# A change to a kernel

A Trainium2 kernel in raw Bass. Each change is traced through the code before it is run; then its result is given, and at the end why.

## The inputs

From the reference program:

~~~python
D_MODEL = 1024
BATCH = 1
SEQ = 512
DEPTH = 1
DEC_BATCH = 1
DEC_SEQ = 64
PAST_LEN = 512
CHUNK = 64
MIX_WIDTH = D_MODEL
R_WIDTH = MIX_WIDTH // 2
R_HEAD = 64
R_HEADS = R_WIDTH // R_HEAD
DECAY_LORA = 64
AAA_LORA = 64
GATE_LORA = 128
R_PROJ = 3 * R_WIDTH + DECAY_LORA + AAA_LORA + GATE_LORA
R_GN_EPS = R_HEAD * 1e-5
M_WIDTH = MIX_WIDTH - R_WIDTH
M_HEADDIM = 64
M_HEADS = M_WIDTH // M_HEADDIM
M_GROUPS = 2
M_STATE = 64
CONV_W = 4
CONV_DIM = M_WIDTH + 2 * M_GROUPS * M_STATE
M_PROJ = M_WIDTH + CONV_DIM + M_HEADS
IN_PROJ = R_PROJ + M_PROJ
N_KEYS = 128
N_EXPERTS = N_KEYS * N_KEYS
P_HEADS = 8
P_QDIM = 256
P_TOPK = 16
PEER_BLOCK = 256
NORM_EPS = 1e-6
kernel_name = 'hymba_rwkv7_mamba2_peer_stream_step'
~~~

The reference program's inputs, by name, type and shape:

~~~text
x_prompt: float32 [1, 512, 1024]
x_sample: float32 [1, 64, 1024]
state_rwkv_shift: float32 [1, 1, 1792]
state_rwkv_wkv: float32 [1, 1, 8, 64, 64]
state_mamba_conv: float32 [1, 1, 3, 768]
state_mamba_ssm: float32 [1, 1, 8, 64, 64]
norm1_w: float32 [1, 1024]
w_in: float32 [1, 1024, 3080]
rwkv_mu: float32 [1, 1792]
rwkv_w0: float32 [1, 512]
rwkv_w2: float32 [1, 64, 512]
rwkv_a0: float32 [1, 512]
rwkv_a2: float32 [1, 64, 512]
rwkv_g2: float32 [1, 128, 512]
rwkv_k_k: float32 [1, 512]
rwkv_k_a: float32 [1, 512]
rwkv_r_k: float32 [1, 8, 64]
rwkv_ln_w: float32 [1, 512]
rwkv_ln_b: float32 [1, 512]
mamba_conv_w: float32 [1, 4, 768]
mamba_conv_b: float32 [1, 768]
mamba_dt_bias: float32 [1, 8]
mamba_A_log: float32 [1, 8]
mamba_D: float32 [1, 8]
mamba_norm_w: float32 [1, 512]
w_out: float32 [1, 1024, 1024]
norm2_w: float32 [1, 1024]
peer_w_q: float32 [1, 1024, 2048]
peer_sub_keys: float32 [1, 2, 128, 128]
peer_u: float32 [1, 16384, 1024]
peer_v: float32 [1, 16384, 1024]
final_norm_w: float32 [1024]
~~~

## The kernel

This version passes the check below. Parts that the changes do not touch are left out, as marked.

~~~python
from contextlib import ExitStack
import numpy as np
import concourse.bass as bass
from concourse import mybir
F32 = mybir.dt.float32
F32R = mybir.dt.float32r
U32 = mybir.dt.uint32
ALU = mybir.AluOpType
ACT = mybir.ActivationFunctionType
AX_X = mybir.AxisListType.X
P = 128
D_MODEL = 1024
# ... lines 13 to 15 left out
HALF = TOK // 2
# ... lines 17 to 19 left out
HEADS = 8
HD = 64
# ... lines 22 to 24 left out
RT = R_PROJ // P
XT_ = CONV_DIM // P
# ... lines 27 to 30 left out
TOPK = 16
# ... lines 32 to 38 left out
TILES = [(0, P, 0, 0), (P, P, P, P), (2 * P, P, 2 * P, 2 * P), (3 * P, P, 3 * P, 3 * P),
         (SEQ, DEC_SEQ, SEQ + 1, SEQ + CONV_W - 1)]
NT = len(TILES)
# ... lines 42 to 44 left out
TB = 32
# ... lines 46 to 50 left out
C_ID, C_ONE, C_TRI, C_REV, C_DINC, C_DEXC = (P * n for n in range(6))
C_MS, C_LT0, C_LEV = (P * n for n in range(6, 9))
# ... lines 53 to 75 left out
def bc(ap, axis, shape):
    return ap.unsqueeze(axis).broadcast_to(shape)
def three_products(pe, out, ah, al, bh, bl, first, last):
    pe.matmul(out, ah, bh, start=first, stop=False)
    pe.matmul(out, ah, bl, start=False, stop=False)
    return pe.matmul(out, al, bh, start=False, stop=last)
class Acts:
    def __init__(self, core, ctx, name, x=None):
# ... lines 84 to 86 left out
class Core:
    def __init__(self, nc, ctx, a):
# ... lines 89 to 95 left out
        self.chains = {name: Chain(self.sem(name + "_chain")) for name in ("pe", "act", "pool", "dve")}
    def sb(self, name, shape, dt=F32, ctx=None):
        return (ctx or self.ctx).enter_context(self.nc.sbuf_tensor(name, shape, dt))
    def sem(self, name):
        return self.ctx.enter_context(self.nc.semaphore(name))
    def bank(self, n):
        return self.psum[:, n % 8, :]
class Chain:
    def __init__(self, sem):
        self.sem, self.n = sem, 0
    def on(self, eng):
        self.eng = eng
        return self
# ... lines 109 to 112 left out
class Gemm:
    def __init__(self, core, ctx, name, acts, count, dram, banks=(0, 1, 2, 3)):
        self.acts = acts
        self.core, self.count, self.dram, self.banks = core, count, dram, banks
# ... lines 117 to 137 left out
    def multiply(self, pe, c, ready=None):
# ... lines 139 to 144 left out
        for half, dt in order:
            if ready is not None and half == 0:
                pe.wait_ge(ready[0], ready[1] + dt + 1)
            cols, w = slice(half * HALF, (half + 1) * HALF), slice(dt * P, (dt + 1) * P)
# ... lines 149 to 153 left out
class Norm:
    def __init__(self, core, ctx, name, acts, which, halves, bank, sq=None):
        self.acts = acts
        self.core, self.which, self.halves, self.b = core, which, halves, bank
# ... lines 158 to 165 left out
        core, ctx, name = self.core, self.ctx, self.name
# ... lines 167 to 192 left out
    def dve(self, dve):
        dve.wait_ge(self.summed, self.b8 + DT)
        for half in range(2):
            cols = slice(half * HALF, (half + 1) * HALF)
            dve.tensor_scalar(self.mean[:, cols], self.core.psum[:, self.b + half, 0:HALF],
                              1.0 / D_MODEL, NORM_EPS, ALU.mult, ALU.add).then_inc(self.meaned, 1)
# ... lines 199 to 212 left out
class MixParams:
# ... lines 214 to 220 left out
    def load(self, sp, a):
        for dst, src in ((self.cst[:, :], a["consts"]), (self.rows[:, :, :], a["rows"]),
                         (self.heads_row[:, :], a["mamba_D"]), (self.w2[:, :], a["w2"]), (self.g2[:, :], a["g2"])):
            sp.dma_start(dst, src).then_inc(self.loaded, 16)
def project_in(core, following):
    nc, a = core.nc, core.a
    with ExitStack() as ctx:
# ... lines 228 to 247 left out
        zeroed = core.sem("pads_zeroed")
# ... lines 249 to 256 left out
        with nc.Block() as block:
            @block.sync
            def _(sp):
# ... lines 260 to 269 left out
                for c in range(NCT - 1):
# ... lines 271 to 274 left out
                    if c < RT:
                        sp.wait_ge(mixed, c + 1)
                        dst = a["pm"][:, c, :]
                    elif c < RT + XT_:
                        sp.wait_ge(silued, c - RT + 1)
                        dst = a["xbc"][:, c - RT, :]
                    else:
                        sp.wait_ge(gemm.taken, c + 1)
                        dst = a["z"][:, c - RT - XT_, :]
                    sp.dma_start(dst, out[:, c % 3, 0:dst.shape[1]]).then_inc(sent[c % 3], 16)
# ... lines 285 to 294 left out
            def _(pool):
                pool.memset(pr[:, :, 0:1], 0.0).then_inc(zeroed, 1)
                pool.memset(px[:, :, 0:CONV_W - 1], 0.0).then_inc(zeroed, 1)
# ... lines 298 to 306 left out
            def _(act):
# ... lines 308 to 314 left out
                act.wait_ge(zeroed, 2)
# ... lines 316 to 363 left out
            def _(dve):
# ... lines 365 to 368 left out
                dve.wait_ge(zeroed, 2)
                for c in range(RT):
# ... lines 371 to 376 left out
                    dve.scalar_tensor_tensor(out=out[:, c % 3, 0:RWIN], in0=tmp[:, 0, 0:RWIN], scalar=mu[:, c:c + 1],
                                             in1=row[:, 1:], op0=ALU.mult, op1=ALU.add).then_inc(mixed, 1)
                    dve.wait_ge(mixed, c + 1)
                for x in range(XT_):
# ... lines 381 to 391 left out
                    dve.scalar_tensor_tensor(out=tmp[:, 1, :], in0=row[:, 3:3 + XWIN], scalar=cw[:, x, 3:4],
                                             in1=tmp[:, 0, :], op0=ALU.mult, op1=ALU.add).then_inc(conved, 1)
# ... lines 394 to 400 left out
def tile_parts():
    parts = [(name, 0) for name in ("A1", "A2", "A2b", "A3", "A4", "A5")]
    between = {1: ("C1", "Y1", "A1"), 2: ("C2", "A2", "Y2", "A2b"), 3: ("C3", "A3", "Y3"), 4: ("A4", "C4"), 5: ("A5",)}
    for i in range(NT):
        parts.append(("B1", i))
        for n in range(1, last_level(i) + 1):
            parts.append((f"L{n}", i))
            for name in between.get(n, ()):
                j = i + {"A": 1, "Y": 0, "C": -1}[name[0]]
                if 0 <= j < NT:
                    parts.append((name, j))
        parts.append(("B5", i))
    return parts + [(f"C{n}", NT - 1) for n in range(1, 5)]
def last_level(i):
    return LEVELS - 1 if TILES[i][1] == P else LEVELS - 2
def mixer_jobs():
    jobs = []
    for part, i in tile_parts():
        one = {
            "A1": [("k", "act"), ("w", "dve"), ("a", "dve"), ("r", "act"), ("v", "act"), ("g", "act"),
                   ("mb", "act"), ("mx", "act"), ("mz", "act")],
# ... lines 422 to 432 stand in the diff
            n = int(part[1])
            one = [(f"q{n}{e}", "dve") for e in range(2)]
            for e in range(2):
                one += [(f"x{n}{e}", "act")] * (n < last_level(i)) + [(f"t{n}{e}", "act")]
            one += {1: [("yo0", "dve"), ("yo1", "dve")], 2: [("yd", "dve")], 3: [("st", "dve")]}.get(n, [])
        jobs += [(name, i, taker) for name, taker in one]
    return jobs
class Banks:
    def __init__(self, core, jobs):
        self.core = core
# ... lines 443 to 449 left out
    def start(self, pe, name, i):
        n = self.number[name, i]
        if n >= 8:
            pe.wait_ge(*self.order[n - 8])
        return self.core.bank(n)
    def finish(self, ins):
        ins.then_inc(self.done, 1)
# ... lines 457 to 460 left out
    def took(self, ins, name, i):
        ins.then_inc(self.order[self.number[name, i]][0], 1)
    def wait_taken(self, eng, name, i):
        eng.wait_ge(*self.order[self.number[name, i]])
def mix(core, params, om):
    nc, a = core.nc, core.a
    with ExitStack() as ctx:
        def sb(name, *shape, dt=F32):
            return core.sb(name, list(shape), dt, ctx)
        cst, rows, heads_row, w2, g2 = params.cst, params.rows, params.heads_row, params.w2, params.g2
        kt, rt = (sb(n, P, HEADS, HD) for n in ("k_tok", "r_tok"))
        vt2, gt3 = sb("v_tok", P, 2, HEADS, HD), sb("g_tok", P, 3, HEADS, HD)
        wa = sb("wa_sigmoid", P, 2, R_WIDTH)
        einc, eneg, eexc = (sb(n, P, HEADS, HD) for n in ("e_inc", "e_neg", "e_exc"))
        dec2 = sb("decay_cols", P, 2, 4, 2)
        kk, km = sb("kk", P, HEADS, HD), sb("k_mod", P, HEADS, HD)
        bh2, kh2 = (sb(n, P, 2, R_WIDTH) for n in ("b_hat", "k_hat"))
        ah, rh = (sb(n, P, R_WIDTH) for n in ("a_hat", "r_hat"))
        bT, kT, aT, rT = (sb(n, P, 4, P) for n in ("b_hatT", "k_hatT", "a_hatT", "r_hatT"))
# ... lines 480 to 490 stand in the diff
        mbt2 = sb("mb_tok", P, 2, P + 2 * HEADS)
        dab = sb("dA_rows", P, HEADS, P)
        cb = sb("cb_masked", P, 2, P)
        csv = sb("cs_cols", P, 2, HEADS)
        ecs2 = sb("cs_exp", P, 2, 2, HEADS)
        hdec2 = sb("h_decay", P, 2, 4)
        seg2 = sb("segments", P, 2, HEADS, P)
        xdt2, xw2 = sb("xdt", P, 2, HEADS, HD), sb("xw", P, 2, HEADS, HD)
        ht = sb("ssm_states", P, 5, 4, HD)
        ym, t2 = sb("y_mamba", P, HEADS, HD), sb("tmp_c", P, HEADS, HD)
        t5 = sb("state_tmp", P, 4, HD)
        msmall = sb("msmall", P, 4, HEADS)
# ... lines 503 to 508 left out
        zeroed = core.sem("states_zeroed")
        tanhs = core.sem("wa_sigmoids")
        states = core.sem("states_ready")
# ... lines 512 to 518 stand in the diff
        l_rdy = core.sem("weights_ready")
        cse = core.sem("cs_exps")
        xdt_rdy = core.sem("xdt_ready")
        rk_rdy = core.sem("rkT_ready")
# ... lines 523 to 535 left out
        frm = [0, 1, 0, 1, 3]
        def b_over(eng, i):
            b.wait_taken(eng, "s", i)
            b.wait_taken(eng, "om", i)
            eng.wait_ge(states, i + 1)
            eng.wait_ge(bonus_v, i + 1)
        def a_over(eng, i):
            eng.wait_ge(hats, 4 * (i + 1))
# ... lines 544 to 570 left out
        with nc.Block() as block:
            @block.sync
            def _(sp):
                def load(i):
                    tok, T, rc, xc = TILES[i]
                    for dst, src in ((pm_in[:, i % 2, :, 0:T], a["pm"][:, :, rc:rc + T]),
# ... lines 577 to 579 left out
                        sp.dma_start(dst, src).then_inc(rows_in[i % 2], 16)
                load(0)
                sp.dma_start(st[:, 3, :, :], a["wkv_in"]).then_inc(par_in, 16)
                sp.dma_start(ht[:, 3, :, :], a["ssm_in"]).then_inc(par_in, 16)
                load(1)
                for i, (tok, T, rc, xc) in enumerate(TILES):
                    b_over(sp, i)
                    if i + 2 < NT:
                        load(i + 2)
                sp.dma_start(a["wkv_out"][:, 0], st[:, 2, :, :]).then_inc(stored, 16)
                sp.dma_start(a["ssm_out"][:, 0], ht[:, 2, :, :]).then_inc(stored, 16)
                sp.dma_start(a["wkv_out"][:, 1], st[:, 4, :, :]).then_inc(stored, 16)
                sp.dma_start(a["ssm_out"][:, 1], ht[:, 4, :, :]).then_inc(stored, 16)
                sp.wait_ge(stored, 64)
# ... lines 594 to 605 stand in the diff
                    o = b.start(pe, name, i)
                    for n, src in enumerate(srcs):
                        ins = pe.transpose(o[0:T, n * P:n * P + src.shape[0]], src,
                                           ident[0:src.shape[0], 0:src.shape[0]])
                    b.finish(ins)
                def four(name, i, T, lhs, rhs):
                    o = b.start(pe, name, i)
                    for q in range(4):
                        ins = pe.matmul(o[0:T, q * T:(q + 1) * T], lhs(q), rhs(q), start=True, stop=True)
                    b.finish(ins)
                def a1(i, tok, T, rc, xc):
# ... lines 617 to 621 left out
                    for name, lhs, rhs in (("w", pmi[0:HD, RT - 2], w2[0:HD, :]), ("a", pmi[HD:P, RT - 2], w2[HD:P, :])):
                        o = b.start(pe, name, i)
                        b.finish(pe.matmul(o[0:T, :], lhs, rhs, start=True, stop=True))
# ... lines 625 to 634 left out
                def a2(i, tok, T, rc, xc):
# ... lines 636 to 649 left out
                    pe.matmul(o[0:T, 0:8], cst[0:T, C_TRI:C_TRI + T], da, start=True, stop=True)
                    pe.matmul(o[0:T, 8:16], cst[0:T, C_REV:C_REV + T], da, start=True, stop=True)
                    b.finish(pe.matmul(o[:, 16:24], core.ones[0:T, :], da, start=True, stop=True))
                    for g in range(2):
                        o = b.start(pe, f"cb{g}", i)
                        gs = slice(g * HD, (g + 1) * HD)
                        b.finish(pe.matmul(o[0:T, 0:T], xbi[gs, 4], xbi[gs, 5], start=True, stop=True))
                def a4(i, tok, T, rc, xc):
                    pe.wait_ge(dab_rdy, i + 1)
                    for g in range(2):
                        four(f"cst{g}", i, T, lambda h: dab[0:T, 4 * g + h, 0:T], lambda h: cst[0:T, C_TRI:C_TRI + T])
                def b1(i, tok, T, rc, xc):
                    b_fence(pe, i)
                    for n, (name, src) in enumerate((("bT", bh2[:, i % 2]), ("kT", kh2[:, i % 2]), ("aT", ah), ("rT", rh))):
                        pe.wait_ge(hats, 4 * i + n + 1)
                        o = b.start(pe, name, i)
                        for q in range(4):
# ... lines 667 to 684 stand in the diff
                        xbi = xbc_in[:, i % 2, :, 0:T]
                        for e in range(2):
                            if n == 1:
# ... lines 688 to 691 left out
                            four(f"q{n}{e}", i, T, lambda q: mT[0:T, e, q, 0:T], lambda q: xx[0:T, e, q, 0:T])
                        for e in range(2):
# ... lines 694 to 696 left out
                            if n < last:
                                four(f"x{n}{e}", i, T, lambda q: xt[0:T, e, q, 0:T], lambda q: pq[0:T, e, q, 0:T])
                            four(f"t{n}{e}", i, T, lambda q: pq[0:T, e, q, 0:T], lambda q: xt[0:T, e, q, 0:T])
                        if n == 1:
                            if i not in (0, 4):
                                b.wait_taken(pe, "st", i - 1)
                            for g in range(2):
                                gs = slice(g * HD, (g + 1) * HD)
                                o = b.start(pe, f"yo{g}", i)
                                b.finish(pe.matmul(o[0:T, 0:4 * HD], xbi[gs, 5], ht[gs, frm[i], :, :],
                                                   start=True, stop=True))
                        if n == 2:
# ... lines 709 to 711 left out
                            for h in range(HEADS):
                                ins = pe.matmul(o[0:T, h * HD:(h + 1) * HD], seg2[0:T, i % 2, h, 0:T],
                                                xdt2[0:T, i % 2, h, :], start=True, stop=True)
                            b.finish(ins)
                        if n == 3:
                            o = b.start(pe, "st", i)
                            for g in range(2):
                                gs = slice(g * HD, (g + 1) * HD)
                                ins = pe.matmul(o[gs, 0:4 * HD], mbt2[0:T, i % 2, gs], xw2[0:T, i % 2, 4 * g:4 * g + 4, :],
                                                start=True, stop=True)
                            b.finish(ins)
                    return run
# ... lines 724 to 772 stand in the diff
                    for q in range(4):
                        ins = pe.transpose(o[:, q * T:(q + 1) * T], flat[0:T, q * P:(q + 1) * P], ident[0:T, 0:T])
                    b.finish(ins)
                def c4(i, tok, T, rc, xc):
                    pe.wait_ge(or_rdy, i + 1)
                    outs("or", i, T, os_)
                run_parts({"A1": a1, "A2": a2, "A4": a4, "B1": b1, "B5": b5, "C4": c4,
                           **{f"L{n}": level(n) for n in range(1, LEVELS)}})
            @block.scalar
            def _(act):
                act.wait_ge(par_in, 7 * 16)
                def take(name, i, dst, cols, func=ACT.Copy, **kw):
                    src = b.get(act, name, i)[0:dst.shape[0], 0:cols]
                    if len(dst.shape) == 3:
                        src = src.rearrange("p (h d) -> p h d", d=dst.shape[2])
                    b.took(act.activation(dst, src, func, **kw), name, i)
                def a1(i, tok, T, rc, xc):
                    a_fence(act, i)
                    vt, gt, mxt, mzt, mbt = vt2[:, i % 2], gt3[:, i % 3], mxt2[:, i % 2], mzt2[:, i % 2], mbt2[:, i % 2]
# ... lines 792 to 823 left out
                def b1(i, tok, T, rc, xc):
                    b_fence(act, i)
                    for name, dst in (("bT", bT), ("kT", kT), ("aT", aT), ("rT", rT)):
                        take(name, i, dst[:, :, 0:T], 4 * T)
                    for e in range(2):
                        take(f"rk{e}", i, rk[0:T, e, :, 0:T], 4 * T)
                def level(n):
                    def run(i, tok, T, rc, xc):
                        for e in range(2):
                            if n < last_level(i):
                                take(f"x{n}{e}", i, xx[0:T, e, :, 0:T], 4 * T)
                            take(f"t{n}{e}", i, xt[0:T, e, :, 0:T], 4 * T)
                        if n == 4:
                            act.wait_ge(mnorm_in, i + 1)
# ... lines 838 to 850 stand in the diff
                def c4(i, tok, T, rc, xc):
                    take("or", i, om[:, 0:4, tok:tok + T], 4 * T)
                run_parts({"A1": a1, "A2": a2, "A4": a4, "B1": b1, "B5": b5, "C2": c2, "C4": c4,
                           **{f"L{n}": level(n) for n in range(1, LEVELS)}})
            @block.gpsimd
# ... lines 856 to 861 stand in the diff
                def row(n, T):
                    return rows[0:T, n, :].rearrange("p (h d) -> p h d", d=HD)
                def per_head(ap, T):
                    return bc(ap, 2, [T, HEADS, HD])
                def a1(i, tok, T, rc, xc):
                    a_fence(pool, i)
                    b.wait_taken(pool, "k", i)
                    link(TT(kk[0:T], kt[0:T], row(2, T), ALU.mult))
                    TT(t0[0:T], kk[0:T], kk[0:T], ALU.mult).then_inc(ksq, 1)
                def a2(i, tok, T, rc, xc):
                    b.wait_taken(pool, "mb", i)
                    pool.tensor_copy(dab[0:T, :, 0:T], bc(mbt2[0:T, i % 2, P + 8:P + 16], 2, [T, HEADS, T])).then_inc(dab_rdy, 1)
                    b.wait_taken(pool, "mx", i)
                    TT(xdt2[0:T, i % 2], mxt2[0:T, i % 2], per_head(mbt2[0:T, i % 2, P:P + 8], T), ALU.mult).then_inc(xdt_rdy, 1)
                def a3(i, tok, T, rc, xc):
                    pool.wait_ge(kmod, i + 1)
                    b.wait_taken(pool, "r", i)
                    link(TT(t1[0:T], rt[0:T], km[0:T], ALU.mult))
                    TT(t1[0:T], t1[0:T], row(4, T), ALU.mult).then_inc(bonus, 1)
                    pool.wait_ge(cse, 3 * (i + 1))
                    pool.wait_ge(xdt_rdy, 2 * i + 1)
                    TT(xw2[0:T, i % 2], xdt2[0:T, i % 2], per_head(ecs2[0:T, i % 2, 1, :], T), ALU.mult).then_inc(xdt_rdy, 1)
                def b1(i, tok, T, rc, xc):
                    b_fence(pool, i)
                    for e in range(2):
                        b.wait_taken(pool, f"m{e}", i)
                        x = xx[0:T, e, :, 0:T]
                        TT(x, x, bc(core.ident[0:T, 0:T], 1, [T, 4, T]), ALU.add).then_inc(x_rdy, 1)
                    for e in range(2):
                        b.wait_taken(pool, f"rk{e}", i)
                        x = rk[0:T, e, :, 0:T]
                        TT(x, x, bc(cst[0:T, C_TRI:C_TRI + T], 1, [T, 4, T]), ALU.mult).then_inc(rk_rdy, 1)
                def l1(i, tok, T, rc, xc):
                    TT(t2[0:T], mxt2[0:T, i % 2], per_head(heads_row[0:T, :], T), ALU.mult).then_inc(skip, 1)
                def y2(i, tok, T, rc, xc):
# ... lines 897 to 899 left out
                    link(TT(ym[0:T], ym[0:T], t2[0:T], ALU.add))
                    link(TT(ym[0:T], ym[0:T], mzt2[0:T, i % 2], ALU.mult))
                    TT(t2[0:T], ym[0:T], ym[0:T], ALU.mult).then_inc(ysq, 1)
                def l5(i, tok, T, rc, xc):
                    pool.wait_ge(yinv, i + 1)
                    yg = ym[0:T].rearrange("p (g h) d -> p g (h d)", g=2)
                    link(TT(yg, yg, bc(msmall[0:T, 1, 0:2], 2, [T, 2, 4 * HD]), ALU.mult))
                    TT(ym[0:T], ym[0:T], row(7, T), ALU.mult).then_inc(om_rdy, 1)
                def b5(i, tok, T, rc, xc):
# ... lines 909 to 911 left out
                    TT(t4[0:T], vt2[0:T, i % 2], per_head(bonus2[0:T, i % 2, :], T), ALU.mult).then_inc(bonus_v, 1)
                def c3(i, tok, T, rc, xc):
                    if i < NT - 1:
                        scale_outputs(pool, link, i, T)
                run_parts({"A1": a1, "A2": a2, "A3": a3, "B1": b1, "L1": l1, "Y2": y2, "L5": l5, "B5": b5, "C3": c3})
            @block.vector
# ... lines 918 to 924 stand in the diff
                def h3(ap):
                    return ap.rearrange("p (h d) -> p h d", d=HD)
                def per_head(ap, T):
                    return bc(ap, 2, [T, HEADS, HD])
                def mask4(c, T):
                    return bc(cst[0:T, c:c + T], 1, [T, 4, T])
                def q4(o, T):
                    return o[0:T, 0:4 * T].rearrange("p (q t) -> p q t", t=T)
                def a1(i, tok, T, rc, xc):
                    a_fence(dve, i)
                    for n, name in enumerate(("w", "a")):
                        o = b.get(dve, name, i)[0:T, :]
                        b.took(TT(wa[0:T, n, :], o, rows[0:T, n, :], ALU.add), name, i)
                def a2(i, tok, T, rc, xc):
                    dve.wait_ge(ksq, i + 1)
                    dve.tensor_reduce(small[0:T, 0, :], t0[0:T], AX_X, ALU.add).then_inc(knorm_in, 1)
# ... lines 941 to 943 left out
                    link(STT(out=t0[0:T], in0=h3(wa[0:T, 1, :]), scalar=1.0, in1=row(3, T), op0=ALU.subtract, op1=ALU.mult))
                    STT(out=km[0:T], in0=t0[0:T], scalar=1.0, in1=kt[0:T], op0=ALU.add, op1=ALU.mult).then_inc(kmod, 1)
# ... lines 946 to 953 left out
                def a3(i, tok, T, rc, xc):
# ... lines 955 to 960 left out
                    TT(h3(bh2[0:T, i % 2, :]), t0[0:T], eneg[0:T], ALU.mult).then_inc(hats, 1)
                    TT(h3(kh2[0:T, i % 2, :]), km[0:T], eneg[0:T], ALU.mult).then_inc(hats, 1)
                def a4(i, tok, T, rc, xc):
                    b.wait_taken(dve, "cs", i)
                    for g in range(2):
# ... lines 966 to 969 left out
                        b.took(ins, f"cst{g}", i)
                    dve.wait_ge(bonus, i + 1)
                    dve.tensor_reduce(bonus2[0:T, i % 2, :], t1[0:T], AX_X, ALU.add).then_inc(bonus_sum, 1)
                def a5(i, tok, T, rc, xc):
                    b.wait_taken(dve, "dec", i)
                    b.wait_taken(dve, "r", i)
                    if i:
                        b.wait_taken(dve, "rT", i - 1)
                    STT(out=h3(ah[0:T, :]), in0=kk[0:T], scalar=-1.0, in1=eexc[0:T], op0=ALU.mult, op1=ALU.mult).then_inc(hats, 1)
                    TT(h3(rh[0:T, :]), rt[0:T], einc[0:T], ALU.mult).then_inc(hats, 1)
                    for g in range(2):
                        dve.wait_ge(seg_exp, 2 * i + g + 1)
                        b.wait_taken(dve, f"cb{g}", i)
                        sg = seg2[0:T, i % 2, 4 * g:4 * g + 4, 0:T]
# ... lines 984 to 990 stand in the diff
                    one = bc(core.ident[0:T, 0:T], 1, [T, 4, T])
                    for e in range(2):
                        masked("ab", e, mT, C_MS)
                    for e in range(2):
                        masked("m", e, xx, C_LEV)
                    b.wait_taken(dve, "ab1", i)
# ... lines 997 to 1005 stand in the diff
                            o = q4(b.get(dve, f"q{n}{e}", i), T)
                            b.took(TT(pq[0:T, e, :, 0:T], o, mask4(C_LEV + n * P, T), ALU.mult), f"q{n}{e}", i)
                        if n == 4:
                            dve.wait_ge(ysq, i + 1)
                            link(dve.tensor_reduce(msmall[0:T, 1, 0:2],
                                                   t2[0:T].rearrange("p (g h) d -> p g (h d)", g=2), AX_X, ALU.add))
                            TS(msmall[0:T, 2, 0:2], msmall[0:T, 1, 0:2], 1.0 / 256, NORM_EPS, ALU.mult,
                               ALU.add).then_inc(mnorm_in, 1)
# ... lines 1014 to 1017 left out
                def y1(i, tok, T, rc, xc):
                    for g in range(2):
                        o = b.get(dve, f"yo{g}", i)[0:T, 0:4 * HD]
                        b.took(TT(ym[0:T, 4 * g:4 * g + 4, :], h3(o),
                                  bc(ecs2[0:T, i % 2, 0, 4 * g:4 * g + 4], 2, [T, 4, HD]), ALU.mult), f"yo{g}", i)
                def y2(i, tok, T, rc, xc):
                    o = b.get(dve, "yd", i)[0:T, :]
                    b.wait_taken(dve, "yo1", i)
                    b.took(TT(ym[0:T], h3(o), ym[0:T], ALU.add), "yd", i)
                def y3(i, tok, T, rc, xc):
                    link(TT(t5[:], ht[:, frm[i]], bc(hdec2[:, i % 2, :], 2, [P, 4, HD]), ALU.mult))
                    o = b.get(dve, "st", i)[:, 0:4 * HD]
                    b.took(TT(ht[:, into[i]], h3(o), t5[:], ALU.add), "st", i)
# ... lines 1031 to 1041 stand in the diff
                    link(TS(small_b[0:T, 1, :], small_b[0:T, 0, :], 1.0 / HD, None, ALU.mult))
                    link(TT(os_[0:T], os_[0:T], per_head(small_b[0:T, 1, :], T), ALU.subtract))
                    link(TT(t1[0:T], os_[0:T], os_[0:T], ALU.mult))
                    link(dve.tensor_reduce(small_b[0:T, 2, :], t1[0:T], AX_X, ALU.add))
                    TS(small_b[0:T, 4, :], small_b[0:T, 2, :], 1.0 / HD, GN_EPS, ALU.mult, ALU.add).then_inc(gnorm_in, 1)
                def c3(i, tok, T, rc, xc):
                    dve.wait_ge(gnorm, i + 1)
                    dve.reciprocal(small_b[0:T, 6, :], small_b[0:T, 5, :]).then_inc(ginv, 1)
                    if i == NT - 1:
                        scale_outputs(dve, link, i, T)
                run_parts({"A1": a1, "A2": a2, "A2b": a2b, "A3": a3, "A4": a4, "A5": a5, "Y1": y1, "Y2": y2, "Y3": y3, "B1": b1, "B5": b5, "C1": c1, "C3": c3,
                           **{f"L{n}": level(n) for n in range(1, LEVELS)}})
def project_out(core, acts, norm, following):
    nc, a = core.nc, core.a
    with ExitStack() as ctx:
        gemm = Gemm(core, ctx, "wout", acts, DT, a["w_out"])
        om = acts.x
        x_in = [core.sem(f"res_in{n}") for n in range(4)]
        high, low, added = core.sem("o_high"), core.sem("o_low"), core.sem("res_added")
        with nc.Block() as block:
# ... lines 1062 to 1085 left out
            def _(act):
                for dt in range(DT):
                    if dt == 2:
                        gemm.split_high(act, 0)
                    act.activation(acts.hi[:, dt, :], om[:, dt, :], ACT.Copy).then_inc(high, 1)
# ... lines 1091 to 1117 left out
def route(core, norm, gemm, jobs, sel, numbers):
    nc, a = core.nc, core.a
    with ExitStack() as ctx:
        def sb(name, *shape, dt=F32):
            return core.sb(name, list(shape), dt, ctx)
# ... lines 1123 to 1132 left out
        sc = sb("scores", P, 2, NT, N_KEYS)
# ... lines 1134 to 1142 left out
        rk = sb("pick_rank", P, 2, NT, TOPK, dt=U32)
# ... lines 1144 to 1148 left out
        ranked, zeroed = core.sem("ranked"), core.sem("scores_zeroed")
# ... lines 1150 to 1152 left out
        with nc.Block() as block:
# ... lines 1154 to 1173 left out
            def _(pool):
                pool.memset(sc[:, :, NT - 1, :], 0.0).then_inc(zeroed, 1)
                def match_keys(h, side):
                    pool.wait_ge(matched, 2 * h + side + 1)
                    e4 = match[:, side].rearrange("p n (a b) -> p n a b", a=TOPK)
                    pool.tensor_tensor(e4, e4, bc(idf[:, h % 2, side], 2, [P, NT, TOPK, TOPK]), ALU.mult).then_inc(keyed, 1)
# ... lines 1180 to 1184 left out
            def _(pe):
                def scores(c):
                    pe.wait_ge(gemm.taken, job_of_q[c] + 1)
                    if c >= 2:
                        pe.wait_ge(s_taken, c - 1)
                    for n, (tok, T, _, _) in enumerate(TILES):
                        bank = core.bank(4 + 2 * (c % 2) + n // 4)
                        ins = pe.matmul(bank[0:T, (n % 4) * P:(n % 4 + 1) * P], qT[:, c % 2, tok:tok + T],
                                        keys[:, c % 2, :], start=True, stop=True)
                    ins.then_inc(s_done, 1)
# ... lines 1195 to 1208 left out
            def _(act):
                def take_scores(c):
                    act.wait_ge(s_done, c + 1)
                    act.wait_ge(zeroed, 1)
# ... lines 1213 to 1247 left out
            def _(dve):
# ... lines 1249 to 1267 left out
                def finish_picks(h):
                    hs = slice(h * TOPK, (h + 1) * TOPK)
                    for side in range(2):
                        dve.wait_ge(keyed, 2 * h + side + 1)
                        e4 = match[:, side].rearrange("p n (a b) -> p n a b", a=TOPK)
                        dve.tensor_reduce(picks[:, :, side, hs], e4, AX_X, ALU.add).then_inc(picked, 1)
# ... lines 1274 to 1324 left out
def spread_gates(core, acts, u, sel, iota):
    nc, a = core.nc, core.a
    with ExitStack() as ctx:
# ... lines 1328 to 1351 left out
        with nc.Block() as block:
            @block.sync
            def _(sp):
# ... lines 1355 to 1359 left out
                def send_gates(it, b):
                    sp.wait_ge(staged, it * PER + (8 * (b + 1) + BANKS))
                    dst = a["gates"][:, :, bass.ds(it * (2 * TB) + b * TB, TB), :].rearrange("g p t j -> p g (t j)")
                    sp.dma_start(dst, stage[:, b].rearrange("p g t j -> p g (t j)")).then_inc(sent[b], 16)
# ... lines 1364 to 1394 left out
            def _(pe):
                pe.sem_inc(hid_done, 4)
                with pe.Fori(0, steps) as it:
                    for g in range(PER):
# ... lines 1399 to 1405 left out
                        if g in AFTER:
# ... lines 1407 to 1409 left out
                            cols = slice(half * HALF, (half + 1) * HALF)
# ... lines 1411 to 1463 left out
def experts(core, acts, u, following):
    nc, a = core.nc, core.a
    with ExitStack() as ctx:
        def sb(name, *shape, dt=F32):
            return core.sb(name, list(shape), dt, ctx)
# ... lines 1469 to 1488 left out
        def groups(whole, loaded, before=None, after=None):
# ... lines 1490 to 1538 left out
        def hidden(pe, g):
            for jj in range(JJ):
# ... lines 1541 to 1543 left out
                for half in range(2):
                    o = core.psum[:, 2 * (jj % 2) + half, 0:HALF]
                    cols = slice(half * HALF, (half + 1) * HALF)
# ... lines 1547 to 1551 left out
        def out(pe, g, par):
            for k in range(OUTS):
# ... lines 1554 to 1558 left out
                for jj in range(JJ):
# ... lines 1560 to 1562 left out
                    cols = slice(half * HALF, (half + 1) * HALF)
# ... lines 1564 to 1620 left out
        def add_out(dve, g, q):
            for k in range(4 * q, 4 * q + 4):
                x = acts.x[:, k // 2, (k % 2) * HALF:(k % 2 + 1) * HALF]
                dve.wait_ge(out_done, g * OUTS + k + 1 + O2)
                dve.tensor_tensor(x, core.psum[:, 4 + k % 4, 0:HALF], x, ALU.add).then_inc(out_added, 1)
# ... lines 1626 to 1661 left out
def finish(core, norm):
    nc, a = core.nc, core.a
    stored = core.sem("y_stored")
    norm.make_room()
    with nc.Block() as block:
        @block.sync
        def _(sp):
            for dt in range(DT):
                sp.wait_ge(norm.scaled, norm.b9 + dt + 2)
                sp.dma_start(a["y"][:, dt, :], norm.y[:, dt, :]).then_inc(stored, 16)
            sp.wait_ge(stored, 16 * DT)
        @block.scalar
        def _(act):
            norm.act_root(act)
        @block.vector
        def _(dve):
            norm.dve(dve)
def build(nc, a):
    with ExitStack() as ctx:
        core = Core(nc, ctx, a)
# ... lines 1682 to 1769 left out
~~~

## The check

Each version is built for the chip and then run in the instruction-level simulator with its race detector on. The run must end, and the outputs must be finite and agree with the reference within bounds. A version can fail by a data race, a semaphore race, a deadlock, NaN or inf, wrong values, a read of memory that it has not written, or a refusal by the build. The simulator fills memory that was never written with NaN and refuses most reads of bytes that still belong to an earlier tile. The race detector takes semaphore waits and drains, with what follows from them, as order. Queue order serves between TensorE's matmuls and transposes, except in the row-tile case below; on another engine it does not order a compute instruction's write after an earlier compute instruction's read, whatever the distance. It also counts as data races, when nothing orders them, two engines on one PSUM bank and 32-partition quadrant, reads included; two matmuls from different row tiles of one tiling mode into one bank and quadrant; and two Pool instructions in which different Q7 cores both read or both write the same 16 partitions, the cores being counted from each operand's start partition. A wait on an engine's compute instruction covers its earlier compute instructions. Most reads of SBUF or PSUM bytes last written under another tensor's name are refused, padding included.

## Change 1, to the kernel above

~~~diff
--- before.py
+++ after.py
@@ -422,11 +422,9 @@
             "A2": [("cinc", "act"), ("cexc", "act"), ("dec", "act"), ("cs", "dve"), ("cb0", "dve"), ("cb1", "dve")],
             "A4": [("cst0", "dve"), ("cst1", "dve")],
             "B1": [("bT", "act"), ("kT", "act"), ("aT", "act"), ("rT", "act")]
-                  + [(f"{name}{e}", "dve") for name in ("ab", "m") for e in range(2)]
-                  + [(f"{name}{e}", "dve") for e in range(2) for name in ("ak", "rb")]
+                  + [(f"{name}{e}", "dve") for name in ("ab", "m", "ak", "rb") for e in range(2)]
                   + [("rk0", "act"), ("rk1", "act")],
-            "B5": [("y0", "act"), ("y1", "act"), ("om", "act"), ("u0", "act"), ("u1", "act"), ("o0", "act"),
-                   ("o1", "act"), ("s", "dve")],
+            "B5": [("y", "act"), ("om", "act"), ("u", "act"), ("o", "act"), ("s", "dve")],
             "C4": [("or", "act")],
         }.get(part, [])
         if part[0] == "L":
@@ -480,11 +478,12 @@
         mT, ak, rb, rk = (sb(n, P, 2, 4, P) for n in ("mT", "akT", "rbT", "rkT"))
         xx, xt = sb("inv", P, 2, 4, P), sb("invT", P, 2, 4, P)
         pq = sb("level", P, 2, 4, P)
-        s0m = sb("s_mid", P, 4, HD)
+        s0d = sb("s_mid_pairs", P, 4, 2, HD)
         st = sb("wkv_states", P, 5, 4, HD)
-        ys, us = sb("y_sol", P, 2, 4, HD), sb("u_sol", P, 2, 4, HD)
+        us = sb("u_sol", P, HEADS, HD)
         os_ = sb("o_tok", P, HEADS, HD)
         t0, t1, t4 = (sb(n, P, HEADS, HD) for n in ("tmp_a", "bonus_prod", "bonus_v"))
+        ys = t0
         small, small_b = sb("small", P, 4, HEADS), sb("small_b", P, 8, HEADS)
         bonus2 = sb("bonus", P, 2, HEADS)
         mxt2, mzt2 = sb("mx_tok", P, 2, HEADS, HD), sb("mz_tok", P, 2, HEADS, HD)
@@ -512,7 +511,7 @@
         hats = core.sem("hats")
         mt_rdy = core.sem("mT_ready")
         x_rdy, xt_rdy = core.sem("inv_first"), core.sem("invT_first")
-        s0_rdy = core.sem("s_mid_ready")
+        s0d_rdy = core.sem("s_mid_pairs_ready")
         exps = core.sem("exps_ready")
         dab_rdy = core.sem("dA_rows_ready")
         seg_exp = core.sem("segments_exp")
@@ -594,12 +593,8 @@
             @block.tensor
             def _(pe):
                 pe.wait_ge(par_in, 7 * 16)
-                pe.wait_ge(zeroed, 2)
+                pe.wait_ge(zeroed, 3)
                 ident = core.ident
-                link = core.chains["pe"].on(pe)
-                def apart(ins, e, T):
-                    if T < P and e == 1:
-                        link(ins)
                 def rows_of(i, T):
                     return (x[:, i % 2, :, 0:T] for x in (pm_in, xbc_in, z_in, dt_in))
                 def turned(name, i, T, srcs):
@@ -667,18 +662,21 @@
                             ins = pe.transpose(o[:, q * T:(q + 1) * T], src[0:T, q * P:(q + 1) * P], ident[0:T, 0:T])
                         b.finish(ins)
                     b.wait_taken(pe, "aT", i)
-                    def score(name, e, lhs, rhs):
-                        es = slice(e * HD, (e + 1) * HD)
-                        four(f"{name}{e}", i, T, lambda q: lhs[es, q, 0:T], lambda q: rhs[es, q, 0:T])
-                    for name, lhs, rhs in (("ab", bT, aT), ("m", aT, bT)):
-                        for e in range(2):
-                            score(name, e, lhs, rhs)
+                    def scores(name, lhs, rhs):
+                        o = [b.start(pe, f"{name}{e}", i) for e in range(2)]
+                        for q in range(4):
+                            for e in range(2):
+                                es = slice(e * HD, (e + 1) * HD)
+                                ins = pe.matmul(o[e][0:T, q * T:(q + 1) * T], lhs[es, q, 0:T], rhs[es, q, 0:T],
+                                                start=True, stop=True)
+                                if q == 3:
+                                    b.finish(ins)
+                    scores("ab", bT, aT)
+                    scores("m", aT, bT)
                     b.wait_taken(pe, "rT", i)
-                    for e in range(2):
-                        for name, lhs, rhs in (("ak", kT, aT), ("rb", bT, rT)):
-                            score(name, e, lhs, rhs)
-                    for e in range(2):
-                        score("rk", e, kT, rT)
+                    scores("ak", kT, aT)
+                    scores("rb", bT, rT)
+                    scores("rk", kT, rT)
                 def level(n):
                     def run(i, tok, T, rc, xc):
                         last = last_level(i)
@@ -724,49 +722,54 @@
                 def b5(i, tok, T, rc, xc):
                     vt, bh, kh = vt2[:, i % 2], bh2[:, i % 2], kh2[:, i % 2]
                     last = last_level(i)
-                    pe.wait_ge(s0_rdy, i + 1)
+                    pe.wait_ge(s0d_rdy, 2 * (i + 1))
+                    cols = [slice(h * HD, (h + 1) * HD) for h in range(HEADS)]
+                    def pair_state(o, lhs, q, first):
+                        pe.matmul(o[0:T, q * P:(q + 1) * P], lhs[:, q, 0:T],
+                                  s0d[:, q].rearrange("p e d -> p (e d)"), start=first, stop=False,
+                                  skip_group_check=True)
+                    def pick(o, lhs, rhs, h, first, last):
+                        return pe.matmul(o[0:T, cols[h]], lhs[0:T, h % 2, h // 2, 0:T], rhs[0:T, h, :],
+                                         start=first, stop=last, skip_group_check=True)
+                    def to_state(o, lhs, rhs, first):
+                        for h in range(HEADS):
+                            q, e = h // 2, h % 2
+                            ins = pe.matmul(o[e * HD:(e + 1) * HD, q * HD:(q + 1) * HD], lhs[0:T, cols[h]],
+                                            rhs[0:T, h, :], start=first and q == 0, stop=not first,
+                                            skip_group_check=True)
+                        return ins
                     for e in range(2):
-                        es = slice(e * HD, (e + 1) * HD)
                         b.wait_taken(pe, f"ak{e}", i)
-                        o = b.start(pe, f"y{e}", i)
-                        for q in range(4):
-                            oo = o[0:T, q * HD:(q + 1) * HD]
-                            apart(pe.matmul(oo, aT[es, q, 0:T], s0m[es, q, :], start=True, stop=False), e, T)
-                            ins = pe.matmul(oo, ak[0:T, e, q, 0:T], vt[0:T, 2 * q + e, :], start=False, stop=True)
-                            if q < 3:
-                                apart(ins, e, T)
-                        b.finish(ins)
+                    o = b.start(pe, "y", i)
+                    for q in range(4):
+                        pair_state(o, aT, q, q == 0)
+                    for h in range(HEADS):
+                        ins = pick(o, ak, vt, h, False, True)
+                    b.finish(ins)
                     pe.wait_ge(om_rdy, i + 1)
                     outs("om", i, T, ym)
+                    pe.wait_ge(rk_rdy, 2 * (i + 1))
+                    u = b.start(pe, "u", i)
+                    o = b.start(pe, "o", i)
+                    for q in range(4):
+                        pair_state(o, rT, q, q == 0)
+                    for h in range(HEADS):
+                        pick(o, rk, vt, h, False, False)
+                    so = b.start(pe, "s", i)
+                    to_state(so, kh, vt, True)
+                    b.wait_taken(pe, "y", i)
                     for e in range(2):
-                        b.wait_taken(pe, f"y{e}", i)
                         b.wait_taken(pe, f"t{last}{e}", i)
-                        o = b.start(pe, f"u{e}", i)
-                        for q in range(4):
-                            ins = pe.matmul(o[0:T, q * HD:(q + 1) * HD], xt[0:T, e, q, 0:T], ys[0:T, e, q, :],
-                                            start=True, stop=True)
-                        b.finish(ins)
+                    for h in range(HEADS):
+                        ins = pick(u, xt, ys, h, True, True)
+                    b.finish(ins)
+                    b.wait_taken(pe, "u", i)
                     for e in range(2):
-                        es = slice(e * HD, (e + 1) * HD)
-                        b.wait_taken(pe, f"u{e}", i)
-                        pe.wait_ge(rk_rdy, 2 * i + e + 1)
-                        o = b.start(pe, f"o{e}", i)
-                        for q in range(4):
-                            oo = o[0:T, q * HD:(q + 1) * HD]
-                            apart(pe.matmul(oo, rT[es, q, 0:T], s0m[es, q, :], start=True, stop=False), e, T)
-                            pe.matmul(oo, rk[0:T, e, q, 0:T], vt[0:T, 2 * q + e, :], start=False, stop=False)
-                            ins = pe.matmul(oo, rb[0:T, e, q, 0:T], us[0:T, e, q, :], start=False, stop=True)
-                            if q < 3:
-                                apart(ins, e, T)
-                        b.finish(ins)
-                    o = b.start(pe, "s", i)
+                        b.wait_taken(pe, f"rb{e}", i)
                     for h in range(HEADS):
-                        q, e = h // 2, h % 2
-                        hs = slice(h * HD, (h + 1) * HD)
-                        oo = o[e * HD:(e + 1) * HD, q * HD:(q + 1) * HD]
-                        pe.matmul(oo, bh[0:T, hs], us[0:T, e, q, :], start=True, stop=False)
-                        ins = pe.matmul(oo, kh[0:T, hs], vt[0:T, h, :], start=False, stop=True)
+                        ins = pick(o, rb, us, h, False, True)
                     b.finish(ins)
+                    b.finish(to_state(so, bh, us, False))
                 def outs(name, i, T, src):
                     flat = src[:, :, :].rearrange("p h d -> p (h d)")
                     o = b.start(pe, name, i)
@@ -838,13 +841,12 @@
                             act.activation(msmall[0:T, 3, 0:2], msmall[0:T, 2, 0:2], ACT.Sqrt).then_inc(mnorm, 1)
                     return run
                 def b5(i, tok, T, rc, xc):
-                    for e in range(2):
-                        take(f"y{e}", i, ys[0:T, e], 4 * HD)
+                    if i + 1 < NT:
+                        act.wait_ge(hats, 4 * (i + 1) + 2)
+                    take("y", i, ys[0:T], 512)
                     take("om", i, om[:, 4:8, tok:tok + T], 4 * T)
-                    for e in range(2):
-                        take(f"u{e}", i, us[0:T, e], 4 * HD)
-                    for e in range(2):
-                        take(f"o{e}", i, os_[0:T, e::2, :], 4 * HD)
+                    take("u", i, us[0:T], 512)
+                    take("o", i, os_[0:T], 512)
                 def c2(i, tok, T, rc, xc):
                     act.wait_ge(gnorm_in, i + 1)
                     act.activation(small_b[0:T, 5, :], small_b[0:T, 4, :], ACT.Sqrt).then_inc(gnorm, 1)
@@ -856,6 +858,7 @@
             def _(pool):
                 pool.memset(st[:, 0, :, :], 0.0).then_inc(zeroed, 1)
                 pool.memset(ht[:, 0, :, :], 0.0).then_inc(zeroed, 1)
+                pool.memset(s0d[:], 0.0).then_inc(zeroed, 1)
                 pool.wait_ge(par_in, 7 * 16)
                 link = core.chains["pool"].on(pool)
                 TT = pool.tensor_tensor
@@ -918,7 +921,7 @@
             def _(dve):
                 link = core.chains["dve"].on(dve)
                 dve.wait_ge(par_in, 7 * 16)
-                dve.wait_ge(zeroed, 2)
+                dve.wait_ge(zeroed, 3)
                 TT, STT, TS = dve.tensor_tensor, dve.scalar_tensor_tensor, dve.tensor_scalar
                 def row(n, T):
                     return rows[0:T, n, :].rearrange("p (h d) -> p h d", d=HD)
@@ -984,7 +987,10 @@
                         TT(sg, sg, bc(cb[0:T, g, 0:T], 1, [T, 4, T]), ALU.mult).then_inc(l_rdy, 1)
                 def b1(i, tok, T, rc, xc):
                     b_fence(dve, i)
-                    TT(s0m[:], st[:, frm[i]], bc(dec2[:, i % 2, :, 0], 2, [P, 4, HD]), ALU.mult).then_inc(s0_rdy, 1)
+                    for e in range(2):
+                        es = slice(e * HD, (e + 1) * HD)
+                        TT(s0d[es, :, e, :], st[es, frm[i]], bc(dec2[es, i % 2, :, 0], 2, [HD, 4, HD]),
+                           ALU.mult).then_inc(s0d_rdy, 1)
                     def masked(name, e, dst, mask):
                         o = q4(b.get(dve, f"{name}{e}", i), T)
                         b.took(TT(dst[0:T, e, :, 0:T], o, mask4(mask, T), ALU.mult), f"{name}{e}", i)
@@ -997,9 +1003,9 @@
                     for e in range(2):
                         link(TT(mT[0:T, e, :, 0:T], mT[0:T, e, :, 0:T], one, ALU.add))
                         TT(xt[0:T, e, :, 0:T], mT[0:T, e, :, 0:T], mask4(C_LT0, T), ALU.mult).then_inc(xt_rdy, 1)
-                    for e in range(2):
-                        masked("ak", e, ak, C_MS)
-                        masked("rb", e, rb, C_TRI)
+                    for name, dst, mask in (("ak", ak, C_MS), ("rb", rb, C_TRI)):
+                        for e in range(2):
+                            masked(name, e, dst, mask)
                 def level(n):
                     def run(i, tok, T, rc, xc):
                         for e in range(2):
@@ -1031,11 +1037,15 @@
                     b.wait_taken(dve, "st", i)
                 def b5(i, tok, T, rc, xc):
                     o = b.get(dve, "s", i)[:, 0:4 * HD]
-                    b.took(TT(t5[:], h3(o), s0m[:], ALU.add), "s", i)
+                    dve.wait_ge(s0d_rdy, 2 * (i + 1))
+                    for e in range(2):
+                        es = slice(e * HD, (e + 1) * HD)
+                        ins = TT(t5[es], h3(o[es]), s0d[es, :, e, :], ALU.add)
+                    b.took(ins, "s", i)
                     b.wait_taken(dve, "s", i)
                     TT(st[:, into[i]], t5[:], bc(dec2[:, i % 2, :, 1], 2, [P, 4, HD]), ALU.mult).then_inc(states, 1)
                 def c1(i, tok, T, rc, xc):
-                    b.wait_taken(dve, "o1", i)
+                    b.wait_taken(dve, "o", i)
                     if i:
                         dve.wait_ge(or_rdy, i)
                     link(dve.tensor_reduce(small_b[0:T, 0, :], os_[0:T], AX_X, ALU.add))
~~~

### Trace

1. Hunks in order.
 - Jobs: B1 becomes ab0, ab1, m0, m1, ak0, ak1, rb0, rb1, rk0, rk1. B5 becomes y, om, u, o, s.
 - Buffers: `s0m` becomes `s0d` [P,4,2,HD]; `us` becomes head-ordered; `ys = t0`.
 - Semaphore `s0_rdy` becomes `s0d_rdy`.
 - PE: `zeroed` waits for 3; `link` and `apart` go.
 - PE B1: `scores` interleaves two banks over q and e.
 - PE B5: rewritten with `pair_state`, `pick` and `to_state`; u, o and s are open together.
 - ACT B5: three whole-bank takes, plus a wait on `hats`.
 - Pool: memset of `s0d`. DVE: waits for 3, makes `s0d` in two halves, takes ak then rb, adds `s` in two halves; c1 waits for "o".

2. Job order against the takers. DVE takes ab0, ab1, m0, m1, then ak0, ak1, rb0, rb1, and later s. ACT takes bT, kT, aT, rT, rk0, rk1, and later y, om, u, o. PE finishes y, om, u, o, s. Inside `scores` the q==3 finishes come for e=0, then e=1. All agree with the list, so the single `done` count still names the right job.

3. Can opening u, o and s early block PE? With s = k, the jobs before it for a 128-token tile are o, u, om, y at k-1..k-4, then t, t, q, q of the last level at k-5..k-8. `b.start` of s waits for the take of the last level's q0; o and u wait for takes of older jobs. ACT and DVE take those before entering B5. For tile 4 the last level is one lower; k-8 is again q0, and k-9 is "or" of tile 3, taken in C4 before L5. In B1, with bT as 0, ak0 is 8 and waits for bT; rk0 is 12 and waits for ab0. No cycle.

4. Row tiles in `scores`. `lhs[es, q, 0:T]` puts e=0 in rows 0-63 and e=1 in rows 64-127. The two run together, but `o[0]` and `o[1]` are different banks. No bank and quadrant is shared by different row tiles.

5. `s0d` contents. Pool zeroes all of it; PE and DVE wait for `zeroed` 3. DVE writes `s0d[es, :, e, :]`, so rows 0-63 fill slot e=0 and rows 64-127 fill slot e=1, the rest staying 0. The inputs `st[es, ...]` and `dec2[es, ...]` start in the same quadrant. Two increments per tile give 2, 4, ..., 10, which matches 2*(i+1). Tile i+1's write comes after `b_fence`. Its body is not printed, but `b_over` waits for "s" taken and `states`, and PE finishes s after every `pair_state`.

6. `pair_state` values. For q=1 the output columns are 128-255, heads 2 and 3, and the contraction is over all 128 partitions of `aT[:, 1]`. The zeros remove the other head. `aT[:, :, 0:T]` is written on all partitions, for T=64 too. `pick` for h=3 uses e=1, q=1 and columns 192-255, and `vt` head 3. The head order in ys, us and os_ agrees.

7. Written bits. In y, q=0 has start=True and clears the whole bank over the T partitions' quadrants, as the Trainium skill's PSUM page gives the zero region. q=1..3 then overwrite, and the picks add. In o the same start comes once, and the rk and rb picks add. In u every pick starts afresh: each clears bits but not data, and nothing accumulates, so the earlier heads' values stay. In s, h=0 clears quadrants 0-1 and h=1 clears quadrants 2-3; h=2..7 overwrite clear columns. The second `to_state`, all start=False, adds. No group loses a partial sum.

8. Was `apart` needed? Before, at T=64 and e=1, rows 64-127 were followed by rows 0-63 in one 64-row mode, one bank. Now `pair_state` uses all 128 rows and `pick` at T=64 uses rows 0-63, which is another tiling mode with overlapping rows. `to_state` always starts at row 0. No pair of different row tiles of one mode meets in a bank.

9. Is `t0` free when ACT writes ys? The t0 writers are Pool A1 and DVE A2/A3. A3(i+1) runs at L3(i); its b_hat product, the last printed t0 read, makes hats 4(i+1)+1 and k_hat makes +2. ACT at B5(0) waits for 6, at B5(3) for 18. At tile 4 no later A part exists, and 18 has already covered A3(4). DVE emits A3(i+1) before its own B5(i), so the wait cannot close a loop. `hats` has only DVE increments, in one order.

10. Is ys safe until PE has read it? While a tile i+2 exists, the next t0 writer is Pool A1(i+2) at L1(i+1), after B1(i+1)'s fence. That fence covers "s" of tile i, finished after the u matmuls. DVE has the same fence. Whether `scale_outputs` touches t0 is not printed.

11. Other reads. PE waits for "y" and both last t before u, for "u" and both rb before the final picks, for both ak before y, and for rk_rdy 2*(i+1) before rk. vt is older than aT on ACT, and PE waited for aT. us is rewritten only after u(i) is done, behind s(i-1) on PE. os_ is rewritten after ACT took "or" of i-1.

12. DVE B5 halves. `t5[es]`, PSUM `o[es]` and `s0d[es, :, e, :]` share a start partition; only one input is PSUM. The increment is on the second, and its wait covers the first, before t5 is read. c1's wait for "o" names an existing job. SBUF falls by 1 KiB per partition: +1 KiB for s0d, -2 KiB for ys.

13. Weighing. No fault follows from the printed lines. The riskiest new access is ACT writing ys into t0, closed by `act.wait_ge(hats, 4 * (i + 1) + 2)` on one side and the B1 fence on the other. What remains uncertain is the left-out fence bodies and `scale_outputs`. The forecast is that the version passes.

Verdict before the run: it passes the check (chance of passing: 86 in 100).

### Result

The version passed the check. It also gave the right result on a Trainium2 chip.

## Why change 1 passed

A near version failed with a data race:

~~~text
RaceCondition: Serialization hazard (Pool instruction with Q7 core 4 reading SBUF partitions 64-79 then Pool instruction with Q7 core 0 reading SBUF partitions 64-79): the earlier instruction is Pool instruction #42 and engine Pool is only synchronized with Pool instructions through #41 when the current instruction issues; two Q7 cores both reading, or both writing, the same 16 SBUF partitions at the same time can corrupt data and hang the Pool engine (seen on trn2 hardware). Make the Pool engine wait for the earlier instruction's completion before it issues the current one.
Earlier instruction:
[cut]
~~~

From that version to this one (the hunks that bear on the fault; 4 others are left out):

~~~diff
--- before.py
+++ after.py
@@ -882,9 +887,4 @@
                 def b1(i, tok, T, rc, xc):
                     b_fence(pool, i)
-                    pool.wait_ge(zeroed, 3)
-                    pool.wait_ge(s0_rdy, i + 1)
-                    for e in range(2):
-                        es = slice(e * HD, (e + 1) * HD)
-                        pool.tensor_copy(s0d[es, :, e, :], s0m[es]).then_inc(s0d_rdy, 1)
                     for e in range(2):
                         b.wait_taken(pool, f"m{e}", i)
@@ -988,5 +988,8 @@
                 def b1(i, tok, T, rc, xc):
                     b_fence(dve, i)
-                    TT(s0m[:], st[:, frm[i]], bc(dec2[:, i % 2, :, 0], 2, [P, 4, HD]), ALU.mult).then_inc(s0_rdy, 1)
+                    for e in range(2):
+                        es = slice(e * HD, (e + 1) * HD)
+                        TT(s0d[es, :, e, :], st[es, frm[i]], bc(dec2[es, i % 2, :, 0], 2, [HD, 4, HD]),
+                           ALU.mult).then_inc(s0d_rdy, 1)
                     def masked(name, e, dst, mask):
                         o = q4(b.get(dve, f"{name}{e}", i), T)
~~~

The easiest place to break was the filling of `s0d` by halves, since slot `e=1` belongs to partitions 64 to 127. This version writes both halves on DVE with `TT(s0d[es, :, e, :], st[es, frm[i]], ...)`. Pool only runs `pool.memset(s0d[:], 0.0)`, and every printed Pool operand starts at partition 0, so core k always serves the same partitions.

The near version had Pool run `pool.tensor_copy(s0d[es, :, e, :], s0m[es])`. For `e=1` the operand starts at 64, and because the cores are counted from the start partition, core 0 reads partitions 64-79. An earlier full-height Pool instruction reads those partitions with core 4. The `e=0` copy covers only 0 to 63 and cannot be that instruction. The printed part of the message does not name the pair. The later one is the `e=1` copy; the earlier one is likely the `xw2` product of Pool's A3, the last printed Pool work before B1 of tile 0. The near version's printed waits on `zeroed` and `s0_rdy` do not name that product's `xdt_rdy`, and the message says Pool is synchronised only through #41, not #42.

The deciding rule comes from the message: two Q7 cores must not both read the same 16 partitions unless Pool waits for the earlier instruction. DVE has no Q7 cores, so moving the split there removes the pair.

The trace in hindsight. The forecast was right. Step 5 came nearest to the deciding point: it establishes that DVE writes both halves of `s0d`, with two increments per tile. It never tests which Q7 core would serve partition 64, so the risk the near version met was left unraised. Step 13 names the `t0` reuse as the riskiest access instead.

The recount agrees: `hats` 6 and 18, `s0d_rdy` 2 to 10, q0 at k-8, and 1 KiB less SBUF. Step 3 uses level counts although `LEVELS` is not printed; steps 5 and 10 lean on unprinted fence bodies or `scale_outputs`, and step 9 on left-out lines of DVE's A2 and A3. For this program the pass settles those doubts in the checker, and the correct chip run supports it.

To carry over. When a copy or product is split into partition halves, check which engine runs it: on Pool, count the Q7 cores from each operand's start partition and, where it and an earlier Pool instruction both read, or both write, the same 16 partitions through different cores, look for a completion wait or a drain between them.
